# A change to a kernel

A Trainium2 kernel in Tile for eight cores. Each change is traced through the code before it is run; then its result is given, and at the end why.

## The inputs

From the reference program:

~~~python
D_MODEL = 1024
BATCH = 1
SEQ = 256
DEPTH = 4
N_MIXERS = 3
Q_BLOCK = 128
RMS_EPS = 1e-6
SB_HEADS = 16
SB_HEAD_DIM = D_MODEL // SB_HEADS
S5_GROUP = 16
S5_GROUPS = D_MODEL // S5_GROUP
S5_STATE = 64
S5_DT_MIN = 1e-3
S5_DT_MAX = 1e-1
MLA_HEADS = 16
MLA_NOPE = 64
MLA_ROPE = 32
MLA_V = 64
MLA_Q_RANK = 384
MLA_KV_RANK = 256
ROPE_THETA = 10000.0
D_FF = 2816
N_EXPERTS = 8
TOP_K = 2
D_FF_EXPERT = 1408
N_SB = (DEPTH + 2) // 3
N_S5 = (DEPTH + 1) // 3
N_MLA = DEPTH // 3
N_DENSE = (DEPTH + 1) // 2
N_MOE = DEPTH // 2
kernel_name = 'hybrid_stickbreak_s5_mla_moe_trunk'
~~~

The reference program's inputs, by name, type and shape, before any split over the cores:

~~~text
x: bfloat16 [1, 256, 1024]
norm_mix: bfloat16 [4, 1024]
norm_ffn: bfloat16 [4, 1024]
final_norm: bfloat16 [1024]
sb_w_qkv: bfloat16 [2, 1024, 3072]
sb_w_o: bfloat16 [2, 1024, 1024]
s5_lambda_re: bfloat16 [1, 64, 64]
s5_lambda_im: bfloat16 [1, 64, 64]
s5_log_dt: bfloat16 [1, 64]
s5_b_re: bfloat16 [1, 64, 64, 16]
s5_b_im: bfloat16 [1, 64, 64, 16]
s5_c_re: bfloat16 [1, 64, 16, 64]
s5_c_im: bfloat16 [1, 64, 16, 64]
s5_d: bfloat16 [1, 1024]
s5_w_glu: bfloat16 [1, 1024, 2048]
mla_w_in: bfloat16 [1, 1024, 672]
mla_q_norm: bfloat16 [1, 384]
mla_w_q_b: bfloat16 [1, 384, 1536]
mla_kv_norm: bfloat16 [1, 256]
mla_w_kv_b: bfloat16 [1, 256, 2048]
mla_w_o: bfloat16 [1, 1024, 1024]
ffn_w_gate_up: bfloat16 [2, 1024, 5632]
ffn_w_down: bfloat16 [2, 2816, 1024]
moe_w_router: bfloat16 [2, 1024, 8]
moe_b_router: bfloat16 [2, 8]
moe_w_gate_up: bfloat16 [2, 8, 1024, 2816]
moe_w_down: bfloat16 [2, 8, 1408, 1024]
~~~

## The kernel

This version passes the check below. Parts that the changes do not touch are left out, as marked.

~~~python
import math
import numpy as np
import ml_dtypes
import concourse.bass as bass
import concourse.tile as tile
from concourse import mybir
BF = mybir.dt.bfloat16
F32 = mybir.dt.float32
F16 = mybir.dt.float16
I32 = mybir.dt.int32
AF = mybir.ActivationFunctionType
OP = mybir.AluOpType
GROUPS = [list(range(8))]
# ... lines 14 to 16 left out
LNEXP, SILU, GELU = "natural_log_exp_and_others", "silu_and_others", "gelu_apprx_tanh_and_others"
# ... lines 18 to 46 left out
    cols["iota"] = np.tile(np.arange(1, 257, dtype=np.float32), (128, 1))
# ... lines 48 to 57 left out
    tau = np.concatenate([np.arange(9), [1], np.arange(7, -1, -1)]).astype(np.float32)
    off = np.concatenate([np.repeat(0.25, 9), [0.0], np.repeat(-0.25, 8)]).astype(np.float32)
    cols["tau"] = np.tile(tau, (128, 1))
# ... lines 61 to 63 left out
    ang = np.arange(256, dtype=np.float32)[:, None] * inv[None, :]
# ... lines 65 to 72 left out
class _Behind:
    def __init__(self, k, eng, after):
        self.k, self.eng, self.after = k, eng, after
    def __getattr__(self, name):
        f = getattr(self.eng, name)
        def g(*a, **kw):
            i = f(*a, **kw)
            self.k.dep(i, self.after, False)
            return i
        return g
class _K:
    def __init__(self, tc, ins, outs, stop=99):
        self.tc, self.nc, self.ins, self.outs, self.stop = tc, tc.nc, ins, outs, stop
        self.after = None
    def t(self, pool, shape, dt, name, tag=None, **kw):
        if name == "ffa":
            kw["bufs"] = 3
        if name in ("na", "L", "W", "ffs", "ffa32", "mqT", "mkT", "mlarr", "mlamx", "mlaP", "mlasm", "mlaPb", "mlaPT"):
            kw["bufs"] = 2
        return pool.tile(shape, dt, name=name, tag=tag or name, **kw)
    def ps(self, name):
        return self.psp.tile([128, 512], F32, name=name, tag="mm")
    def dep(self, inst, after, sync=True):
        cls = mybir.DependencyClass.Sync if sync else mybir.DependencyClass.NoSync
        self.tc.add_manual_dep(
            inst.ins, after.ins.name, mybir.DependencyInfo(cls, mybir.DependencyReason.DATA), reason="pace"
        )
    def rsqrt(self, out, in_, scale):
        self.nc.scalar.activation(out, in_, AF.Ln, scale=scale, bias=self.epst[0 : in_.shape[0], :])
        self.nc.scalar.activation(out, out, AF.Exp, scale=-0.5)
    def pre(self, name):
        return self.tc.keep_in_program_order(self.nc.scalar.preload_act_table_set(name))
    def load(self, out, in_):
        i = self.nc.sync.dma_start(out=out, in_=in_)
        if self.after is not None:
            self.dep(i, self.after)
        return i
    def exchange(self, dst, src, **kw):
        with self.tc.collective(replica_groups=GROUPS, shared_outs=[dst], sems=1) as cc:
            (recv,) = cc.sems
            inc = cc.remote_dma_broadcast_einops(dst, src, remote_sem=recv, **kw)
            self.xw = cc.wait_inc(recv, inc, acquire=[dst])
    def consts(self):
# ... lines 116 to 124 stand in the diff
            c[k] = T[:, o : o + v.shape[1]]
            o += v.shape[1]
        c["ident"] = c["ij"][:, 0:128]
        zz = self.t(cp, [128, 512], BF, "zero512")
        nc.vector.memset(zz[:], 0.0)
        c["zero512"], c["zeros"] = zz[:], zz[:, 0:128]
        on = self.t(cp, [128, 256], BF, "onesc")
        nc.gpsimd.memset(on[:, 0:128], 1.0)
        nc.gpsimd.memset(on[:, 128:256], -1.0)
        c["ones"], c["negones"] = on[:, 0:128], on[:, 128:256]
        of = self.t(cp, [1, 32], F32, "onesf")
        nc.gpsimd.memset(of[:], 1.0)
# ... lines 137 to 145 stand in the diff
        c["selw"] = sw[:]
        ff, rope, own = _const_f()
        arr = np.concatenate(list(ff.values()), 1).astype(np.float32)
        tf = nc.inline_tensor(arr, name="ctab_f")
        TF = self.t(cp, [128, arr.shape[1]], F32, "ctabf")
        self.load(TF[:], tf[:, :])
        o = 0
        for k, v in ff.items():
            c[k] = TF[:, o : o + v.shape[1]]
            o += v.shape[1]
    def consts3(self):
        nc, cp, c = self.nc, self.cp, self.c
        ff, rope, own = _const_f()
        rt = nc.inline_tensor(rope, name="ctab_rope")
        R = self.t(cp, [128, 512], F32, "rope")
# ... lines 161 to 163 left out
        self.ropeown = self.t(cp, [128, 64], F32, "ropeown")
        self.load(self.ropeown[64:96, :], ownt[bass.ds(self.pid, 1), :, :].rearrange("a p f -> (a p) f"))
        oht = nc.inline_tensor(np.eye(8, dtype=np.float32), name="ctab_oh")
        self.oneh = self.t(cp, [128, 8], F32, "oneh")
        self.load(self.oneh[:], oht[bass.ds(self.pid, 1), :].rearrange("a e -> (a e)").partition_broadcast(128))
    def warm(self, n, rhs):
        for _ in range(n):
            self.nc.tensor.matmul(
                self.wps[:, 0 : rhs.free_size()], lhsT=self.c["zeros"][0 : rhs.shape[0], :], rhs=rhs, start=True, stop=True
            )
    def pump(self, after, *closures):
        self.after = after
        for f in closures:
            f()
# ... lines 178 to 195 stand in the diff
        mm = nc.tensor.matmul(ps[:, 0:77], lhsT=self.gnat[:], rhs=self.c["ident"][0:77, 0:77], start=True, stop=True)
        self.dep(mm, self.pin, False)
        nc.vector.tensor_copy(self.g[:, 32:77], ps[:, 32:77])
    def gain(self, kind, l):
        o = {"mix": 8 * l, "ffn": 32 + 8 * l, "fin": 64}[kind]
        return self.g[:, o : o + 8]
    def start(self):
        nc, cp, ins, sp = self.nc, self.cp, self.ins, self.sp
# ... lines 204 to 228 stand in the diff
            ps = self.ps("htp")
            for j in range(2):
# ... lines 231 to 237 stand in the diff
            if k % 2:
# ... lines 239 to 246 stand in the diff
        ps = self.ps("xops")
        for k in range(8):
            mm = nc.tensor.matmul(
                ps[:, k * 32 : k * 32 + 32], lhsT=self.xo[:, k * 128 : k * 128 + 128], rhs=ident[0:32, 0:32], start=True, stop=True
# ... lines 251 to 253 left out
    def norm(self, g, f32=False, nxt=None):
        nc, sp = self.nc, self.sp
        x = self.x
        sq = self.t(sp, [128, 8, 32], BF, "sq")
        nc.vector.tensor_tensor(sq[:], x[:], x[:], op=OP.mult)
        xg = self.t(sp, [128, 8, 32], F32, "xg")
        nc.gpsimd.tensor_tensor(xg[:], x[:], g.unsqueeze(2).to_broadcast([128, 8, 32]), op=OP.mult)
        ps = self.ps("ssq")
        for k in range(8):
            nc.tensor.matmul(ps[:, 0:32], lhsT=self.c["ones"], rhs=sq[:, k, :], start=(k == 0), stop=(k == 7))
        self.warm(4, sq[:].rearrange("p k n -> p (k n)"))
        rs = self.t(sp, [128, 32], F32, "rs")
# ... lines 266 to 269 left out
        rb = rs[:].unsqueeze(1).to_broadcast([128, 8, 32])
        self.hop = nc.vector.tensor_tensor(h[:], xg[:], rb, op=OP.mult)
        if not f32:
            return h
# ... lines 274 to 279 stand in the diff
        self.exchange(
            hall[:].rearrange("p r k n -> p r (k n)"), h[:].rearrange("p k n -> p (k n)"), repeat="R p f -> S p R f"
        )
        return hall
    def reduce_add(self, pss, hook=None, warm=6):
        nc = self.nc
        part = self.t(self.hp, [128, 8, 8, 32], F16, "part")
        for j, ps in enumerate(pss):
            dst = part[:, :, 2 * j : 2 * j + 2, :].rearrange("p s k n -> p k s n")
            src = ps[:].rearrange("p (k s n) -> p k s n", k=2, s=8)
            if j % 2:
                nc.scalar.copy(dst, src)
            else:
                nc.vector.tensor_copy(dst, src)
# ... lines 294 to 307 stand in the diff
        nc = self.nc
        pss = []
        for j in range(4):
            ps = self.ps("opj")
            for q in range(2):
                m = 2 * j + q
                for i in range(nk):
                    mm = nc.tensor.matmul(
# ... lines 316 to 320 left out
                    )
# ... lines 322 to 328 stand in the diff
            self.pin = nc.tensor.matmul(
# ... lines 330 to 336 stand in the diff
                pt[:, b * 128 : b * 128 + 128], lhsT=vT[:, b * 128 : b * 128 + 128], rhs=self.c["ident"], start=True, stop=True
            )
# ... lines 339 to 345 stand in the diff
        kT = self.t(sp, [128, 256], F16, "kT")
        ps = self.ps("sbqk")
        for i in range(2):
            for k in range(8):
                m = nc.tensor.matmul(
                    ps[:, i * 256 : i * 256 + 256], lhsT=wq[:, k, i * 128 : i * 128 + 128], rhs=ht(k), start=(k == 0), stop=(k == 7)
# ... lines 352 to 360 stand in the diff
        L = [self.t(sp, [128, 384], F16, "L") for _ in R2]
        W = [self.t(sp, [128, 384], F16, "W") for _ in R2]
        na = [self.t(sp, [128, 384], F32, "na") for _ in R2]
        for hd in R2:
            nc.tensor.matmul(pz[hd][:, 0:384], lhsT=c["ident"], rhs=c["masksb"], start=True, stop=False)
# ... lines 366 to 383 left out
        po = self.ps("sbo")
        oT = self.t(sp, [128, 256], F16, "oT")
        for hd in R2:
            nc.tensor.matmul(po[hs[hd], 0:256], lhsT=v[:, 0, hs[hd]], rhs=W[hd][:, 0:256], start=True, stop=False)
# ... lines 388 to 395 stand in the diff
            ps = self.ps("ffg")
            for half in range(2):
                for k in range(8):
                    mm = nc.tensor.matmul(
                        ps[0:m, half * 256 : half * 256 + 256],
                        lhsT=gu[:, k, half * 352 + 128 * i : half * 352 + 128 * i + m],
                        rhs=hall[:, :, k, :],
                        start=(k == 0),
                        stop=(k == 7),
# ... lines 405 to 414 stand in the diff
        return self.out_proj([dn[0:m, i, :] for i, m in enumerate((128, 128, 96))], 3, acts)
    def moe(self, l, slot, pump, pump2):
# ... lines 417 to 447 stand in the diff
                nc.tensor.matmul(
                    pq[0:32, k * 128 : k * 128 + 128], lhsT=h[:, 4 * q + k, :], rhs=c["ident"], start=True, stop=True
                )
            if q:
# ... lines 452 to 503 stand in the diff
        for q in range(2):
            ps = self.ps("xs")
# ... lines 506 to 538 left out
            nc.tensor.matmul(pg[:, j * 128 : j * 128 + 128], lhsT=selg[:, j, :], rhs=c["ident"], start=True, stop=True)
        sgt = self.t(sp, [128, 256], F16, "selgt")
        nc.scalar.copy(sgt[:], pg[:, 0:256])
        dn = self.w[f"mdn{slot}"]
        y = self.t(self.hp, [128, 1024], F16, "moey", "recv")
        py = [self.ps("mdn") for _ in range(2)]
# ... lines 545 to 552 left out
        for q in range(4):
# ... lines 554 to 557 left out
            dst = part[:, :, 2 * q : 2 * q + 2, :].rearrange("p s k n -> p k s n")
            src = ps[:].rearrange("p (k s n) -> p k s n", k=2, s=8)
            if ch:
                V.tensor_tensor(dst, dst, src, op=OP.add)
            elif q % 2:
                self.act_last = nc.scalar.copy(dst, src)
            else:
# ... lines 565 to 571 stand in the diff
            ld(lam[:, 0, :], ins["s5_lambda_re"][0])
            ld(lam[:, 1, :], ins["s5_lambda_im"][0])
            ldt = T([128, 8], BF, "s5ldt")
            ld(ldt[:], ins["s5_log_dt"][0, :].partition_broadcast(128))
            b = T([128, 2, 8, 16], BF, "s5b")
            for i, nm in enumerate(("s5_b_re", "s5_b_im")):
                for q in range(2):
                    ld(b[64 * q : 64 * q + 64, i], ins[nm][0].rearrange("g p c -> p g c"))
            cn = T([128, 2, 64], BF, "s5cn")
            ld(cn[:, 0, :], ins["s5_c_re"][0].rearrange("g c p -> (g c) p"))
            ld(cn[:, 1, :], ins["s5_c_im"][0].rearrange("g c p -> (g c) p"))
            dn = T([8, 16], BF, "s5dn")
            ld(dn[:], ins["s5_d"][0, :].rearrange("(g c) -> g c", c=16))
            self.s5l = (T, lam, ldt, b, cn, dn)
# ... lines 586 to 601 stand in the diff
                    ps[:, 8 * i : 8 * i + 8], lhsT=lam2[:, i].rearrange("g a p -> g (a p)"), rhs=i8, start=True, stop=True
                )
                self.dep(mm, self.pin, False)
                nc.tensor.matmul(
                    ps[:, 64 + 128 * i : 192 + 128 * i],
                    lhsT=cn2[:, i].rearrange("g a p -> g (a p)"),
                    rhs=c["ident"],
                    start=True,
                    stop=True,
# ... lines 611 to 655 stand in the diff
            frac(ph[:], pht[:])
            self.s5a = (T, b, cc, ccn, dgd, lre, lim, ang, mag, m8, ph, frac)
    def s5_pre_b(self):
        nc, cp, ins, c = self.nc, self.cp, self.ins, self.c
        T, b, cc, ccn, dgd, lre, lim, ang, mag, m8, ph, frac = self.s5a
# ... lines 661 to 674 left out
        nc, cp, ins, c = self.nc, self.cp, self.ins, self.c
        T, b, cc, ccn, dgd, lre, lim, ang, mag, m8, ph, frac = self.s5a
# ... lines 677 to 780 left out
                    nc.tensor.matmul(ps[:, o : o + 128], lhsT=c["ident"], rhs=dgd[:, g, :], start=False, stop=True)
# ... lines 782 to 786 left out
    def s5(self, l, pump):
        nc, sp, c, V = self.nc, self.sp, self.c, self.nc.vector
# ... lines 789 to 792 left out
        py = self.ps("s5y")
# ... lines 794 to 807 left out
        fl = lambda a: a.rearrange("p g n -> p (g n)")
# ... lines 809 to 865 left out
        V.scalar_tensor_tensor(fl(m[:]), th[:], 1.0, pg[:, 0:256], op0=OP.add, op1=OP.mult)
        md = self.t(sp, [128, 8, 32], F16, "s5md")
        self.exchange(md[:], m[:], rearrange="R p S n -> S p R n")
# ... lines 869 to 875 stand in the diff
            for k in range(8):
# ... lines 877 to 879 left out
        for j in range(2):
            for k in range(8):
                nc.tensor.matmul(
# ... lines 883 to 885 left out
                    start=(k == 0),
# ... lines 887 to 893 stand in the diff
        pn = self.ps("mlan")
        for j in range(5):
            o = 0 if j < 3 else 32
            nc.tensor.matmul(pn[:, o : o + 32], lhsT=c["ones"], rhs=sq[:, j, :], start=(j in (0, 3)), stop=(j in (2, 4)))
        gq = self.g[:, 72:77]
        V.tensor_tensor(cc[:], cc[:], gq.unsqueeze(2).to_broadcast([128, 5, 32]), op=OP.mult)
        rs = self.t(sp, [128, 64], F32, "mlars")
        self.rsqrt(rs[:], pn[:, 0:64], 1.0)
        pay = self.mlapay
        V.tensor_tensor(pay[:, 0:3, :], cc[:, 0:3], rs[:, 0:32].unsqueeze(1).to_broadcast([128, 3, 32]), op=OP.mult)
# ... lines 904 to 910 stand in the diff
        wq, wqs, wkv, wo = self.w["wqb"], self.w["wqsw"], self.w["wkvb"], self.w["mlao"]
        rope = c["rope"].rearrange("p (a n) -> p a n", a=2)
        tr = lambda j: call[:, :, j, :].rearrange("p r n -> p n r")
        scale = 96.0 ** -0.5
        R2 = range(2)
        hs = [slice(64 * hd, 64 * hd + 64) for hd in R2]
        qT = [self.t(sp, [128, 256], F16, "mqT") for _ in R2]
        kT = [self.t(sp, [128, 256], F16, "mkT") for _ in R2]
        pq, pS, P, Pb, PT, sm = [], [], [], [], [], []
# ... lines 920 to 942 left out
            nc.tensor.matmul(p_[:, 0:384], lhsT=c["ident"], rhs=c["maskml"], start=True, stop=False)
# ... lines 944 to 983 left out
    def weights(self):
# ... lines 985 to 1000 stand in the diff
                self.load(
                    a[:, :, i * 352 : i * 352 + 352],
                    ins["ffn_w_gate_up"][s, :, bass.ds(pid * 352 + i * 2816, 352)].rearrange("(k p) c -> p k c", p=128),
                )
            b = T([128, 3, 1024], f"dn{s}", tag="dn")
# ... lines 1006 to 1016 stand in the diff
            nc.gpsimd.tensor_copy(bf[:], b[:])
            w[f"router{s}"], w[f"rbias{s}"] = f, bf
# ... lines 1019 to 1049 left out
        def moeg(s, k0, k1):
            gu = w.setdefault(f"mgu{s}", [])
            for k in range(k0, k1):
                a = self.mp.tile([128, 2816], BF, name=f"mgu{s}_{k}", tag=f"mgu{k}")
                for i in range(2):
                    self.load(
                        a[:, i * 1408 : i * 1408 + 1408],
                        ins["moe_w_gate_up"][s, 0, k * 128 : k * 128 + 128, i * 1408 : i * 1408 + 1408],
                    )
                gu.append(a)
        def moed(s, i0, i1):
# ... lines 1061 to 1063 left out
            for i in range(i0, i1, 2):
                e = min(i + 2, i1)
                self.load(b[:, i:e, :], ins["moe_w_down"][s, 0, i * 128 : e * 128, :].rearrange("(k p) c -> p k c", p=128))
# ... lines 1067 to 1084 stand in the diff
    def build(self):
        tc, nc = self.tc, self.nc
        self.pid = nc.sync.partition_id()
        with (
# ... lines 1089 to 1092 left out
            tc.sbuf_pool(name="hp", bufs=1) as self.hp,
            tc.psum_pool(name="psp", bufs=7) as self.psp,
# ... lines 1095 to 1105 stand in the diff
            nc.gpsimd.memset(self.zs[:], 0.0)
# ... lines 1107 to 1117 stand in the diff
                    self.s5_pre_a()
                    self.dep(self.pre(SILU), self.magop, False)
                    self.s5_pre_b()
                    self.pre(LNEXP)
# ... lines 1122 to 1133 stand in the diff
    def rest(self):
        early = self.wp
        with self.tc.sbuf_pool(name="late", bufs=1) as late:
# ... lines 1137 to 1145 left out
            if self.stop > 4:
# ... lines 1147 to 1153 stand in the diff
            if self.stop > 7:
# ... lines 1155 to 1162 stand in the diff
~~~

## The check

Each version is built for the chip and then run in the instruction-level simulator with its race detector on. The run must end, and the outputs must be finite and agree with the reference within bounds. A version can fail by a data race, a semaphore race, a deadlock, NaN or inf, wrong values, a read of memory that it has not written, or a refusal by the build. The simulator fills memory that was never written with NaN and refuses most reads of bytes that still belong to an earlier tile. Tile gives a tile its slot at its first write; tiles of one tag take their slots in the order in which the code first writes them, while other ready work may be reordered; a deadlock over slots is found when the kernel is built.

## Change 1, to the kernel above

~~~diff
--- before.py
+++ after.py
@@ -116,9 +116,10 @@
         nc, cp = self.nc, self.cp
         bfc = _const_bf()
         arr = np.concatenate(list(bfc.values()), 1).astype(ml_dtypes.bfloat16)
-        tb = nc.inline_tensor(arr, name="ctab_bf")
-        T = self.t(cp, [128, arr.shape[1]], BF, "ctab")
-        nc.scalar.dma_start(out=T[:], in_=tb[:, :])
+        t0 = nc.inline_tensor(np.ascontiguousarray(arr[:, 0:256]), name="ctab_id")
+        self.tb = nc.inline_tensor(np.ascontiguousarray(arr[:, 256:]), name="ctab_bf")
+        T = self.ctab = self.t(cp, [128, arr.shape[1]], BF, "ctab")
+        nc.scalar.dma_start(out=T[:, 0:256], in_=t0[:, :])
         o = 0
         self.c = c = {}
         for k, v in bfc.items():
@@ -137,9 +138,7 @@
         c["onesf"] = of[:]
     def consts2(self):
         nc, cp, c = self.nc, self.cp, self.c
-        idf = self.t(cp, [128, 128], F32, "identf")
-        nc.gpsimd.tensor_copy(idf[:], c["ident"])
-        c["identf"] = idf[:]
+        self.load(self.ctab[:, 256:], self.tb[:, :])
         sw = self.t(cp, [128, 8, 240], BF, "selw")
         nc.gpsimd.memset(sw[:], 0.0)
         nc.gpsimd.tensor_copy(sw[:, :, 112:128], c["ident"].rearrange("p (s c) -> p s c", s=8))
@@ -178,18 +177,18 @@
         self.after = None
     def gains(self):
         nc, cp, ins = self.nc, self.cp, self.ins
-        nat = self.t(cp, [77, 128], BF, "gnat")
-        L = lambda o, i: nc.scalar.dma_start(out=o, in_=i)
-        L(nat[0:32, :], ins["norm_mix"][:, :].rearrange("l (k p) -> (l k) p", p=128))
+        nat = self.gnat = self.t(cp, [77, 128], BF, "gnat")
+        nc.scalar.dma_start(out=nat[0:32, :], in_=ins["norm_mix"][:, :].rearrange("l (k p) -> (l k) p", p=128))
+        ps = self.ps("gps")
+        self.g = self.t(cp, [128, 77], F32, "gains")
+        nc.tensor.matmul(ps[:, 0:32], lhsT=nat[0:32, :], rhs=self.c["ident"][0:32, 0:32], start=True, stop=True)
+        nc.vector.tensor_copy(self.g[:, 0:32], ps[:, 0:32])
+    def gain_loads(self):
+        nat, ins = self.gnat, self.ins
         self.load(nat[32:64, :], ins["norm_ffn"][:, :].rearrange("l (k p) -> (l k) p", p=128))
         self.load(nat[64:72, :], ins["final_norm"][:].rearrange("(k p) -> k p", p=128))
         self.load(nat[72:75, :], ins["mla_q_norm"][0, :].rearrange("(k p) -> k p", p=128))
         self.load(nat[75:77, :], ins["mla_kv_norm"][0, :].rearrange("(k p) -> k p", p=128))
-        ps = self.ps("gps")
-        self.g = self.t(cp, [128, 77], F32, "gains")
-        nc.tensor.matmul(ps[:, 0:32], lhsT=nat[0:32, :], rhs=self.c["ident"][0:32, 0:32], start=True, stop=True)
-        nc.vector.tensor_copy(self.g[:, 0:32], ps[:, 0:32])
-        self.gnat = nat
     def gains2(self):
         nc = self.nc
         ps = self.ps("gps")
@@ -204,25 +203,24 @@
         big = self.t(self.mp, [128, 11, 1024], BF, "xbig", "mdn")
         xt, junk, xo = big[:, 0:2, :], big[:, 4:6, :], big[0:32, 6, :]
         xn = ins["x"][0, :, :].rearrange("(j p) d -> p j d", p=128)
-        self.load(xt[:, 0, :], xn[:, 0, :])
-        nc.scalar.dma_start(out=xt[:, 1, :], in_=xn[:, 1, :])
+        for j in range(2):
+            self.load(xt[:, j, :], xn[:, j, :])
         self.consts()
-        self.sbw(0)
         self.gains()
+        self.pre(LNEXP)
+        self.sbw(0, 0)
+        self.consts2()
+        self.sbw(0, 1)
         xr = ins["x"][0, :, :].rearrange("(n r) d -> r n d", r=8)
         self.load(xo, xr[bass.ds(self.pid, 1), :, :].rearrange("a n d -> (a n) d"))
         ident = self.c["ident"]
         ss = self.t(sp, [128, 2], F32, "ss0")
-        self.warm(11, self.c["zero512"])
-        nc.scalar.activation(junk[:, 1, :], xt[:, 1, :], AF.Square, accum_out=ss[:, 1:2])
+        self.warm(7, self.c["zero512"])
         nc.vector.scalar_tensor_tensor(
             junk[:, 0, :], xt[:, 0, :], 1.0, xt[:, 0, :], op0=OP.mult, op1=OP.mult, accum_out=ss[:, 0:1]
         )
+        nc.scalar.activation(junk[:, 1, :], xt[:, 1, :], AF.Square, accum_out=ss[:, 1:2])
         rs = self.t(sp, [128, 2], F32, "rs0")
-        self.rsqrt(rs[:], ss[:], 1.0 / 1024)
-        dg = self.t(sp, [128, 2, 128], F16, "diag0")
-        for j in range(2):
-            nc.vector.tensor_scalar(dg[:, j, :], ident, rs[:, j : j + 1], None, op0=OP.mult)
         hall = self.t(self.hp, [128, 8, 256], F16, "hall")
         g = self.gain("mix", 0)
         for k in range(8):
@@ -231,7 +229,7 @@
                 nc.tensor.matmul(
                     ps[:, j * 128 : j * 128 + 128],
                     lhsT=xt[:, j, k * 128 : k * 128 + 128],
-                    rhs=dg[:, j, :],
+                    rhs=ident,
                     start=True,
                     stop=True,
                 )
@@ -239,8 +237,23 @@
                 nc.scalar.activation(hall[:, k, :], ps[:, 0:256], AF.Copy, scale=g[:, k : k + 1])
             else:
                 nc.vector.tensor_scalar(hall[:, k, :], ps[:, 0:256], g[:, k : k + 1], None, op0=OP.mult)
+            if k == 3:
+                self.rsqrt(rs[:], ss[:], 1.0 / 1024)
+        dg = self.t(sp, [128, 2, 128], F16, "diag0")
+        for j in range(2):
+            nc.vector.tensor_scalar(dg[:, j, :], ident, rs[:, j : j + 1], None, op0=OP.mult)
+        self.dg0 = dg
         self.xo = xo
         return lambda k: hall[:, k, :]
+    def start_scale(self):
+        nc = self.nc
+        ps = self.ps("rs0b")
+        nc.tensor.matmul(
+            ps[:, 0:256], lhsT=self.c["ones"], rhs=self.dg0[:].rearrange("p j t -> p (j t)"), start=True, stop=True
+        )
+        rsb = self.t(self.sp, [128, 256], F32, "rs0b")
+        nc.scalar.copy(rsb[:], ps[:, 0:256])
+        return rsb[:]
     def own_residual(self):
         nc, cp, ident = self.nc, self.cp, self.c["ident"]
         self.x = self.t(cp, [128, 8, 32], F32, "xT")
@@ -274,6 +287,38 @@
         hf = self.t(sp, [128, 8, 32], F32, "hf")
         nc.vector.tensor_tensor(hf[:], xg[:], rb, op=OP.mult)
         return h, hf
+    def late_norm(self, g, nxt=None):
+        nc, sp = self.nc, self.sp
+        x = self.x
+        xg = self.t(sp, [128, 8, 32], F16, "h")
+        self.hop = nc.vector.tensor_tensor(xg[:], x[:], g.unsqueeze(2).to_broadcast([128, 8, 32]), op=OP.mult)
+        sq = self.t(sp, [128, 8, 32], BF, "sq")
+        nc.scalar.activation(sq[:], x[:], AF.Square)
+        ps = self.ps("ssq")
+        for k in range(8):
+            nc.tensor.matmul(ps[:, 0:32], lhsT=self.c["ones"], rhs=sq[:, k, :], start=(k == 0), stop=(k == 7))
+        rs = self.t(sp, [128, 32], F32, "rs")
+        self.rsqrt(rs[:], ps[:, 0:32], 1.0 / 1024)
+        if nxt is not None:
+            self.pre(nxt)
+        return xg, rs
+    def late_gather(self, g, nxt=None):
+        xg, rs = self.late_norm(g, nxt)
+        hall = self.t(self.hp, [128, 8, 8, 32], F16, "hall")
+        rall = self.t(self.hp, [128, 8, 32], F32, "rall")
+        self.warm(8, xg[:].rearrange("p k n -> p (k n)"))
+        self.exchange2(
+            (hall[:].rearrange("p r k n -> p r (k n)"), xg[:].rearrange("p k n -> p (k n)"), dict(repeat="R p f -> S p R f")),
+            (rall[:], rs[:], dict(repeat="R p f -> S p R f")),
+        )
+        return hall, rall
+    def exchange2(self, *xs):
+        with self.tc.collective(replica_groups=GROUPS, shared_outs=[x[0] for x in xs], sems=len(xs)) as cc:
+            incs = [
+                cc.remote_dma_broadcast_einops(dst, src, remote_sem=sem, **kw) for (dst, src, kw), sem in zip(xs, cc.sems)
+            ]
+            for (dst, _, _), sem, inc in zip(xs, cc.sems, incs):
+                self.xw = cc.wait_inc(sem, inc, acquire=[dst])
     def gather(self, h, kk=8):
         hall = self.t(self.hp, [128, 8, kk, 32], F16, "hall")
         self.warm(9, h[:].rearrange("p k n -> p (k n)"))
@@ -294,14 +339,16 @@
         if hook is not None:
             hook()
         self.reduce_part(part, warm)
-    def reduce_part(self, part, warm=6):
+    def reduce_part(self, part, warm=6, table=None):
         nc = self.nc
         recv = self.t(self.hp, [128, 8, 256], F16, "recv")
         self.exchange(recv[:], part[:].rearrange("p s k n -> p s (k n)"), rearrange="R p S f -> S p R f")
         self.warm(warm, part[:].rearrange("p s k n -> p (s k n)")[:, 0:512])
         ps = self.ps("rsum")
         for r in range(8):
-            nc.tensor.matmul(ps[:, 0:256], lhsT=self.c["ident"], rhs=recv[:, r, :], start=(r == 0), stop=(r == 7))
+            mm = nc.tensor.matmul(ps[:, 0:256], lhsT=self.c["ident"], rhs=recv[:, r, :], start=(r == 0), stop=(r == 7))
+            if r == 0 and table is not None:
+                self.dep(self.pre(table), mm)
         xf = self.x[:].rearrange("p k n -> p (k n)")
         nc.vector.tensor_tensor(xf, xf, ps[:, 0:256], op=OP.add)
     def out_proj(self, w, nk, rhs):
@@ -322,7 +369,7 @@
             pss.append(ps)
         self.last_mm = mm
         return pss
-    def values(self, pairs):
+    def values(self, pairs, scale=None):
         nc, sp = self.nc, self.sp
         ps = self.ps("vT")
         for i, (w, r) in enumerate(pairs):
@@ -330,7 +377,10 @@
                 ps[:, 0:256], lhsT=w, rhs=r, start=(i == 0), stop=(i == len(pairs) - 1)
             )
         vT = self.t(sp, [128, 256], F16, "vTs")
-        nc.scalar.copy(vT[:], ps[:, 0:256])
+        if scale is None:
+            nc.scalar.copy(vT[:], ps[:, 0:256])
+        else:
+            nc.vector.tensor_tensor(self.tv(vT[:], scale), self.tv(ps[:, 0:256], scale), scale, op=OP.mult)
         pt = self.ps("vt2")
         for b in range(2):
             nc.tensor.matmul(
@@ -339,7 +389,9 @@
         v = self.t(sp, [128, 2, 128], F16, "v")
         nc.vector.tensor_copy(v[:].rearrange("p b d -> p (b d)"), pt[:, 0:256])
         return v
-    def sb(self, ht, slot, pump):
+    def tv(self, a, scale):
+        return a if len(scale.shape) == 2 else a.rearrange("p (n r) -> p n r", r=8)
+    def sb(self, ht, scale, slot, pump):
         nc, sp, c = self.nc, self.sp, self.c
         wq, wo = self.w[f"sbqkv{slot}"], self.w[f"sbo{slot}"]
         qT = self.t(sp, [128, 256], F16, "qT")
@@ -352,9 +404,13 @@
                 )
                 if i == k == 0:
                     self.pump(m, *pump)
-        nc.scalar.activation(qT[:], ps[:, 0:256], AF.Copy, scale=0.125)
-        nc.vector.tensor_copy(kT[:], ps[:, 256:512])
-        v = self.values([(wq[:, k, 256:384], ht(k)) for k in range(8)])
+        if scale is None:
+            scale = self.start_scale()
+        nc.vector.scalar_tensor_tensor(
+            self.tv(qT[:], scale), self.tv(ps[:, 0:256], scale), 0.125, scale, op0=OP.mult, op1=OP.mult
+        )
+        nc.vector.tensor_tensor(self.tv(kT[:], scale), self.tv(ps[:, 256:512], scale), scale, op=OP.mult)
+        v = self.values([(wq[:, k, 256:384], ht(k)) for k in range(8)], scale)
         hs = [slice(64 * hd, 64 * hd + 64) for hd in range(2)]
         R2 = range(2)
         pz = [self.ps("sbz") for _ in R2]
@@ -388,8 +444,9 @@
             nc.tensor.matmul(po[hs[hd], 128:256], lhsT=v[:, 1, hs[hd]], rhs=W[hd][:, 256:384], start=False, stop=True)
         nc.vector.tensor_copy(oT[:], po[:, 0:256])
         return self.out_proj([wo[:]], 1, [oT[:].rearrange("p (n r) -> p r n", r=8)])
-    def ffn(self, hall, slot, pump):
+    def ffn(self, hall, rall, slot, pump):
         nc, sp = self.nc, self.sp
+        rv = rall[:].rearrange("p r n -> p (r n)")
         gu, dn = self.w[f"gu{slot}"], self.w[f"dn{slot}"]
         acts = []
         for i, m in enumerate((128, 128, 96)):
@@ -405,10 +462,14 @@
                     )
                     if i == half == k == 0:
                         self.pump(mm, *pump)
-            s = self.t(sp, [128, 256], F32, "ffs")
-            nc.scalar.activation(s[0:m], ps[0:m, 0:256], AF.Silu)
+            t = self.t(sp, [128, 256], F32, "ffs")
+            nc.vector.tensor_tensor(t[0:m], ps[0:m, 0:256], rv[0:m], op=OP.mult)
+            s = self.t(sp, [128, 256], F16, "vTs")
+            nc.scalar.activation(s[0:m], t[0:m], AF.Silu)
+            u = self.t(sp, [128, 256], F16, "qT")
+            nc.vector.tensor_tensor(u[0:m], ps[0:m, 256:512], rv[0:m], op=OP.mult)
             a = self.t(sp, [128, 256], F16, "ffa")
-            fm = nc.vector.tensor_tensor(a[0:m], ps[0:m, 256:512], s[0:m], op=OP.mult)
+            fm = nc.vector.tensor_tensor(a[0:m], u[0:m], s[0:m], op=OP.mult)
             self.ffm = getattr(self, "ffm", []) + [fm]
             acts.append(a[0:m])
         self.pre(LNEXP)
@@ -417,31 +478,22 @@
         nc, sp, c, V = self.nc, self.sp, self.c, self.nc.vector
         x, g = self.x, self.gain("ffn", l)
         fl = lambda a: a.rearrange("p k n -> p (k n)")
+        h = self.t(sp, [128, 8, 32], F16, "h")
+        V.tensor_tensor(h[:], x[:], g.unsqueeze(2).to_broadcast([128, 8, 32]), op=OP.mult)
         sq = self.t(sp, [128, 8, 32], BF, "sq")
-        V.tensor_tensor(sq[:], x[:], x[:], op=OP.mult)
-        xg = self.t(sp, [128, 8, 32], F32, "xg")
-        nc.gpsimd.tensor_tensor(xg[:], x[:], g.unsqueeze(2).to_broadcast([128, 8, 32]), op=OP.mult)
+        nc.scalar.activation(sq[:], x[:], AF.Square)
+        wr = self.w[f"router{slot}"]
+        pl = self.ps("rt")
+        for k in range(8):
+            nc.tensor.matmul(pl[0:32, 0:8], lhsT=x[:, k, :], rhs=wr[:, k, :], start=(k == 0), stop=(k == 7))
         pt = self.ps("ssqt")
         for k in range(8):
             nc.tensor.matmul(pt[0:32, 0:1], lhsT=sq[:, k, :], rhs=c["ones"][:, 0:1], start=(k == 0), stop=(k == 7))
-        ps = self.ps("ssq")
-        for k in range(8):
-            nc.tensor.matmul(ps[:, 0:32], lhsT=c["ones"], rhs=sq[:, k, :], start=(k == 0), stop=(k == 7))
         rt = self.t(sp, [32, 1], F32, "rst")
-        rs = self.t(sp, [128, 32], F32, "rs")
-        nc.scalar.activation(rt[:], pt[0:32, 0:1], AF.Ln, scale=1.0 / 1024, bias=self.epst[0:32, :])
-        nc.scalar.activation(rs[:], ps[:, 0:32], AF.Ln, scale=1.0 / 1024, bias=self.epst[:, :])
-        nc.scalar.activation(rt[:], rt[:], AF.Exp, scale=-0.5)
-        nc.scalar.activation(rs[:], rs[:], AF.Exp, scale=-0.5)
-        wr = self.w[f"router{slot}"]
-        pl = self.ps("rt")
-        for k in range(8):
-            nc.tensor.matmul(pl[0:32, 0:8], lhsT=xg[:, k, :], rhs=wr[:, k, :], start=(k == 0), stop=(k == 7))
-        h = self.t(sp, [128, 8, 32], F16, "h")
-        V.tensor_tensor(h[:], xg[:], rs[:].unsqueeze(1).to_broadcast([128, 8, 32]), op=OP.mult)
+        self.rsqrt(rt[:], pt[0:32, 0:1], 1.0 / 1024)
         lg = self.t(sp, [32, 8], F32, "lg")
         V.scalar_tensor_tensor(lg[:], pl[0:32, 0:8], rt[:], self.w[f"rbias{slot}"][:], op0=OP.mult, op1=OP.add)
-        ht = self.t(sp, [32, 1032], F16, "ht")
+        ht = self.t(sp, [32, 1024], F16, "ht")
         for q in range(2):
             pq = self.ps("http")
             for k in range(4):
@@ -452,52 +504,54 @@
                 nc.scalar.copy(ht[:, 512:1024], pq[0:32, :])
             else:
                 V.tensor_copy(ht[:, 0:512], pq[0:32, :])
+        pay = self.t(sp, [32, 8, 3], F32, "rpay")
         top = self.t(sp, [32, 8], F32, "top")
         V.max(top[:], lg[:])
         nv = self.t(sp, [32, 1], F32, "rnv")
         V.tensor_scalar(nv[:], top[:, 0:1], -1.0, None, op0=OP.mult)
         ex = self.t(sp, [32, 8], F32, "rex")
         nc.scalar.activation(ex[:], lg[:], AF.Exp, bias=nv[:])
-        pm = self.t(sp, [32, 8], F32, "rpm")
+        V.tensor_copy(pay[:, :, 2], rt[:].to_broadcast([32, 8]))
         rsum = self.t(sp, [32, 1], F32, "rrs")
-        V.scalar_tensor_tensor(pm[:], lg[:], top[:, 1:2], ex[:], op0=OP.is_ge, op1=OP.mult, accum_out=rsum[:])
-        V.reciprocal(rsum[:], rsum[:])
-        V.tensor_scalar(ht[:, 1024:1032], pm[:], rsum[:], None, op0=OP.mult)
+        V.scalar_tensor_tensor(pay[:, :, 0], lg[:], top[:, 1:2], ex[:], op0=OP.is_ge, op1=OP.mult, accum_out=rsum[:])
+        V.tensor_copy(pay[:, :, 1], rsum[:].to_broadcast([32, 8]))
         self.pre(SILU)
-        hall = self.t(self.hp, [128, 2, 1032], F16, "hall")
-        self.exchange(hall[:], ht[:], repeat="R (j p) f -> S (R p) j f", sizes=dict(p=16))
-        self.warm(10, fl(h[:]))
-        gall = self.t(sp, [128, 2, 8], F32, "gall")
-        V.tensor_tensor(gall[:], hall[:, :, 1024:1032], self.oneh[:].unsqueeze(1).to_broadcast([128, 2, 8]), op=OP.mult)
+        hall = self.t(self.hp, [128, 2, 1024], F16, "hall")
+        gr = self.t(self.hp, [128, 2, 3], F32, "rall")
+        self.exchange2(
+            (hall[:], ht[:], dict(repeat="R (j p) f -> S (R p) j f", sizes=dict(p=16))),
+            (gr[:], pay[:], dict(rearrange="R (j p) S f -> S (R p) j f", sizes=dict(p=16))),
+        )
+        self.warm(16, fl(h[:]))
+        m = self.t(sp, [128, 2], BF, "gm")
+        V.tensor_scalar(m[:], gr[:, :, 0], 0.0, None, op0=OP.is_gt)
         ge = self.t(sp, [128, 2], F32, "ge")
-        V.tensor_reduce(ge[:], gall[:], axis=mybir.AxisListType.X, op=OP.add)
-        m = self.t(sp, [128, 2], BF, "gm")
-        V.tensor_scalar(m[:], ge[:], 0.0, None, op0=OP.is_gt)
         pc = self.ps("cnt")
         nc.tensor.matmul(pc[:, 0:2], lhsT=c["triu"], rhs=m[:], start=True, stop=False)
         nc.tensor.matmul(pc[:, 1:2], lhsT=c["ones"], rhs=m[:, 0:1], start=False, stop=True)
         cm = self.t(sp, [128, 2], F32, "gcm")
         V.tensor_tensor(cm[:], pc[:, 0:2], m[:], op=OP.mult)
+        V.reciprocal(ge[:], gr[:, :, 1])
+        V.tensor_tensor(ge[:], ge[:], gr[:, :, 0], op=OP.mult)
         pn = self.ps("cntn")
         for j in range(2):
             nc.tensor.matmul(pn[0:1, 0:1], lhsT=c["ones"][:, 0:1], rhs=m[:, j : j + 1], start=(j == 0), stop=(j == 1))
         part = self.t(self.hp, [128, 8, 8, 32], F16, "part")
-        self.moe_chunk(slot, 0, hall, cm, ge, part, pump, pump2)
+        self.moe_chunk(slot, 0, hall, cm, ge, gr, part, pump, pump2)
         ci = self.t(sp, [1, 1], I32, "gci")
         V.tensor_copy(ci[:], pn[0:1, 0:1])
         E = mybir.EngineType
         n = nc.values_load(ci[0:1, 0:1], engines=[E.PE, E.DVE, E.Activation, E.Pool], min_val=0, max_val=256)
         with self.tc.If(n > 128, preferred_fallthrough_block=False):
-            self.moe_chunk(slot, 1, hall, cm, ge, part, (), ())
-        self.dep(nc.scalar.preload_act_table_set(LNEXP), self.act_last, False)
-        self.reduce_part(part)
-    def moe_chunk(self, slot, ch, hall, cm, ge, part, pump, pump2):
+            self.moe_chunk(slot, 1, hall, cm, ge, gr, part, (), ())
+        self.reduce_part(part, 0, LNEXP)
+    def moe_chunk(self, slot, ch, hall, cm, ge, gr, part, pump, pump2):
         nc, sp, c, V = self.nc, self.sp, self.c, self.nc.vector
         iota = c["iota"][:, 128 * ch : 128 * ch + 128]
         sel = self.t(sp, [128, 2, 128], F16, "sel")
         selg = self.t(sp, [128, 2, 128], F16, "selg")
         for j in range(2):
-            V.tensor_scalar(sel[:, j, :], iota, cm[:, j : j + 1], None, op0=OP.is_equal)
+            V.tensor_scalar(sel[:, j, :], iota, cm[:, j : j + 1], gr[:, j, 2:3], op0=OP.is_equal, op1=OP.mult)
         for j in range(2):
             nc.gpsimd.tensor_scalar(selg[:, j, :], iota, cm[:, j : j + 1], ge[:, j : j + 1], op0=OP.is_equal, op1=OP.mult)
         xs = self.t(self.hp, [128, 8, 128], F16, "xsel")
@@ -565,7 +619,12 @@
                 V.tensor_copy(dst, src)
     def s5_loads(self, pp):
         nc, cp, ins, c = self.nc, self.cp, self.ins, self.c
-        ld = lambda o, i: nc.gpsimd.dma_start(out=o, in_=i)
+        first = []
+        def ld(o, i):
+            d = nc.gpsimd.dma_start(out=o, in_=i)
+            if not first:
+                self.dep(d, self.after)
+            first.append(d)
         if True:
             T = lambda shape, dt, name: pp.tile(shape, dt, name=name)
             lam = T([8, 2, 64], BF, "s5lam")
@@ -586,16 +645,17 @@
     def s5_pre_a(self):
         nc, cp, ins, c = self.nc, self.cp, self.ins, self.c
         T, lam, ldt, b, cn, dn = self.s5l
+        V, A = _Behind(self, nc.vector, self.pin), _Behind(self, nc.scalar, self.pin)
         if True:
             i8 = c["ident"][0:8, 0:8]
             lam2 = T([8, 2, 2, 64], BF, "s5lam2")
-            nc.vector.tensor_copy(lam2[:, :, 0, :], lam[:])
-            nc.vector.tensor_copy(lam2[:, :, 1, :], lam[:])
+            V.tensor_copy(lam2[:, :, 0, :], lam[:])
+            V.tensor_copy(lam2[:, :, 1, :], lam[:])
             cn2 = T([128, 2, 2, 64], BF, "s5cn2")
-            nc.vector.tensor_copy(cn2[:, :, 0, :], cn[:])
-            nc.vector.tensor_copy(cn2[:, :, 1, :], cn[:])
+            V.tensor_copy(cn2[:, :, 0, :], cn[:])
+            V.tensor_copy(cn2[:, :, 1, :], cn[:])
             dn2 = T([8, 8, 16], BF, "s5dn2")
-            nc.vector.tensor_copy(dn2[:], dn[:].unsqueeze(1).to_broadcast([8, 8, 16]))
+            V.tensor_copy(dn2[:], dn[:].unsqueeze(1).to_broadcast([8, 8, 16]))
             ps = self.ps("s5p0")
             for i in range(2):
                 mm = nc.tensor.matmul(
@@ -611,45 +671,45 @@
                 )
             nc.tensor.matmul(ps[:, 16:24], lhsT=dn2[:].rearrange("g s c -> g (s c)"), rhs=i8, start=True, stop=True)
             sm = T([128, 24], F32, "s5sm")
-            nc.vector.tensor_copy(sm[:], ps[:, 0:24])
+            V.tensor_copy(sm[:], ps[:, 0:24])
             cc = T([128, 2, 8, 16], F32, "s5cc")
-            nc.scalar.mul(cc[:].rearrange("p i g c -> p (i g c)"), ps[:, 64:320], 1.0 / 16)
+            A.mul(cc[:].rearrange("p i g c -> p (i g c)"), ps[:, 64:320], 1.0 / 16)
             ccn = T([128, 2, 8, 16], F32, "s5ccn")
-            nc.scalar.mul(ccn[:].rearrange("p i g c -> p (i g c)"), ps[:, 64:320], -1.0 / 16)
+            A.mul(ccn[:].rearrange("p i g c -> p (i g c)"), ps[:, 64:320], -1.0 / 16)
             dgd = T([128, 8, 128], F16, "s5dgd")
             for g in range(8):
-                nc.scalar.activation(dgd[:, g, :], c["ident"], AF.Copy, scale=sm[:, 16 + g : 17 + g])
+                A.activation(dgd[:, g, :], c["ident"], AF.Copy, scale=sm[:, 16 + g : 17 + g])
             lre, lim, dsc = sm[:, 0:8], sm[:, 8:16], sm[:, 16:24]
             dt = T([128, 8], F32, "s5dt")
-            nc.scalar.activation(dt[:], ldt[:], AF.Exp)
+            A.activation(dt[:], ldt[:], AF.Exp)
             magl = T([128, 8], F32, "s5magl")
-            nc.vector.tensor_tensor(magl[:], lre, dt[:], op=OP.mult)
+            V.tensor_tensor(magl[:], lre, dt[:], op=OP.mult)
             f1 = T([128, 8], F32, "s5f1")
-            nc.vector.tensor_tensor(f1[:], lim, dt[:], op=OP.mult)
-            nc.vector.tensor_scalar(f1[:], f1[:], 1.0 / (2 * math.pi), None, op0=OP.mult)
+            V.tensor_tensor(f1[:], lim, dt[:], op=OP.mult)
+            V.tensor_scalar(f1[:], f1[:], 1.0 / (2 * math.pi), None, op0=OP.mult)
             MAGIC = 12582912.0
             def frac(a, tmp):
-                nc.vector.tensor_scalar(tmp, a, MAGIC, None, op0=OP.add)
-                nc.vector.tensor_scalar(tmp, tmp, MAGIC, None, op0=OP.subtract)
-                nc.vector.tensor_tensor(a, a, tmp, op=OP.subtract)
+                V.tensor_scalar(tmp, a, MAGIC, None, op0=OP.add)
+                V.tensor_scalar(tmp, tmp, MAGIC, None, op0=OP.subtract)
+                V.tensor_tensor(a, a, tmp, op=OP.subtract)
             t8 = T([128, 8], F32, "s5t8")
             frac(f1[:], t8[:])
             ang = T([128, 8, 18], F32, "s5ang")
             tmp = T([128, 8, 18], F32, "s5tmp")
             tau = c["tau"].unsqueeze(1).to_broadcast([128, 8, 18])
-            nc.vector.tensor_tensor(ang[:], f1[:].unsqueeze(2).to_broadcast([128, 8, 18]), tau, op=OP.mult)
-            nc.vector.tensor_tensor(ang[:], ang[:], c["off"].unsqueeze(1).to_broadcast([128, 8, 18]), op=OP.add)
+            V.tensor_tensor(ang[:], f1[:].unsqueeze(2).to_broadcast([128, 8, 18]), tau, op=OP.mult)
+            V.tensor_tensor(ang[:], ang[:], c["off"].unsqueeze(1).to_broadcast([128, 8, 18]), op=OP.add)
             frac(ang[:], tmp[:])
             mag = T([128, 8, 18], F32, "s5mag")
-            nc.vector.tensor_tensor(mag[:], magl[:].unsqueeze(2).to_broadcast([128, 8, 18]), tau, op=OP.mult)
-            self.magop = nc.scalar.activation(mag[:], mag[:], AF.Exp)
+            V.tensor_tensor(mag[:], magl[:].unsqueeze(2).to_broadcast([128, 8, 18]), tau, op=OP.mult)
+            self.magop = A.activation(mag[:], mag[:], AF.Exp)
             m8 = T([128, 8], F32, "s5m8")
-            nc.scalar.activation(m8[:], magl[:], AF.Exp, scale=8.0)
+            A.activation(m8[:], magl[:], AF.Exp, scale=8.0)
             ph = T([128, 8, 32], F32, "s5ph")
             f8 = T([128, 8], F32, "s5f8")
-            nc.vector.tensor_scalar(f8[:], f1[:], 8.0, None, op0=OP.mult)
+            V.tensor_scalar(f8[:], f1[:], 8.0, None, op0=OP.mult)
             frac(f8[:], t8[:])
-            nc.vector.tensor_tensor(
+            V.tensor_tensor(
                 ph[:], f8[:].unsqueeze(2).to_broadcast([128, 8, 32]), c["niota"].unsqueeze(1).to_broadcast([128, 8, 32]), op=OP.mult
             )
             pht = T([128, 8, 32], F32, "s5pht")
@@ -869,7 +929,7 @@
         V.scalar_tensor_tensor(self.x[:], md[:], 0.5, self.x[:], op0=OP.mult, op1=OP.add)
     def mla(self, l, pump):
         nc, sp, c, V = self.nc, self.sp, self.c, self.nc.vector
-        h = self.norm(self.gain("mix", l))
+        h, rx = self.late_norm(self.gain("mix", l))
         win, wsw = self.w["win"], self.w["winsw"]
         ps = self.ps("mlac")
         for j in range(5):
@@ -887,7 +947,13 @@
                     stop=(k == 7),
                 )
         cc = self.t(sp, [128, 5, 32], F32, "mlacc")
-        V.tensor_copy(cc[:].rearrange("p j n -> p (j n)"), ps[:, 0:160])
+        rope1 = self.t(sp, [128, 2, 32], F32, "mlar0")
+        V.tensor_tensor(
+            rope1[64:96], self.ropeown[64:96, :].rearrange("p (a n) -> p a n", a=2), rx[64:96, :].unsqueeze(1).to_broadcast([32, 2, 32]), op=OP.mult
+        )
+        V.tensor_tensor(
+            cc[:], ps[:, 0:160].rearrange("p (j n) -> p j n", j=5), rx[:].unsqueeze(1).to_broadcast([128, 5, 32]), op=OP.mult
+        )
         sq = self.t(sp, [128, 5, 32], BF, "mlasq")
         V.scalar_tensor_tensor(sq[:, 0:3], cc[:, 0:3], 1.0 / 384, cc[:, 0:3], op0=OP.mult, op1=OP.mult)
         V.scalar_tensor_tensor(sq[:, 3:5], cc[:, 3:5], 1.0 / 256, cc[:, 3:5], op0=OP.mult, op1=OP.mult)
@@ -904,7 +970,7 @@
         V.tensor_tensor(pay[:, 3:5, :], cc[:, 3:5], rs[:, 32:64].unsqueeze(1).to_broadcast([128, 2, 32]), op=OP.mult)
         r1 = self.t(sp, [128, 2, 32], F32, "mlar1")
         V.tensor_tensor(
-            r1[64:96].rearrange("p a n -> p (a n)"), ps[64:96, 160:224], self.ropeown[64:96, :], op=OP.mult
+            r1[64:96].rearrange("p a n -> p (a n)"), ps[64:96, 160:224], rope1[64:96].rearrange("p a n -> p (a n)"), op=OP.mult
         )
         V.tensor_tensor(pay[64:96, 5, :], r1[64:96, 0, :], r1[64:96, 1, :], op=OP.add)
         call = self.gather(pay, 6)
@@ -985,16 +1051,17 @@
         nc, ins, pid = self.nc, self.ins, self.pid
         self.w = w = {}
         T = lambda shape, name, dt=BF, tag=None: self.wp.tile(shape, dt, name=name, tag=tag or name)
-        def sbw(s):
-            a = T([128, 8, 384], f"sbqkv{s}", tag="sbqkv")
-            for i in range(3):
-                self.load(
-                    a[:, :, i * 128 : i * 128 + 128],
-                    ins["sb_w_qkv"][s, :, bass.ds(pid * 128 + i * 1024, 128)].rearrange("(k p) c -> p k c", p=128),
-                )
-            b = T([128, 1024], f"sbo{s}", tag="sbo")
-            self.load(b[:], ins["sb_w_o"][s])
-            w[f"sbqkv{s}"], w[f"sbo{s}"] = a, b
+        def sbw(s, part=None):
+            if part in (None, 0):
+                a = w[f"sbqkv{s}"] = T([128, 8, 384], f"sbqkv{s}", tag="sbqkv")
+                for i in range(3):
+                    self.load(
+                        a[:, :, i * 128 : i * 128 + 128],
+                        ins["sb_w_qkv"][s, :, bass.ds(pid * 128 + i * 1024, 128)].rearrange("(k p) c -> p k c", p=128),
+                    )
+            if part in (None, 1):
+                b = w[f"sbo{s}"] = T([128, 1024], f"sbo{s}", tag="sbo")
+                self.load(b[:], ins["sb_w_o"][s])
         def ffw(s):
             a = T([128, 8, 704], f"gu{s}", tag="gu")
             for i in range(2):
@@ -1006,11 +1073,12 @@
             for i, m in enumerate((128, 128, 96)):
                 self.load(b[0:m, i, :], ins["ffn_w_down"][s, 128 * i : 128 * i + m, :])
             w[f"gu{s}"], w[f"dn{s}"] = a, b
-        def router(s):
+        def router(s, l):
             a = T([128, 8, 8], f"routerb{s}")
             self.load(a[:], ins["moe_w_router"][s].rearrange("(k p) e -> p k e", p=128))
             f = T([128, 8, 8], f"router{s}", F32)
-            nc.gpsimd.tensor_copy(f[:], a[:])
+            g = self.gain("ffn", l).unsqueeze(2).to_broadcast([128, 8, 8])
+            nc.gpsimd.tensor_tensor(f[:], a[:], g, op=OP.mult)
             b = T([32, 8], f"rbiasb{s}")
             self.load(b[:], ins["moe_b_router"][s, :].partition_broadcast(32))
             bf = T([32, 8], f"rbias{s}", F32)
@@ -1067,18 +1135,30 @@
         self.sbw, self.ffw, self.router, self.glu, self.mlaw, self.moeg, self.moed = sbw, ffw, router, glu, mla, moeg, moed
     def finish(self):
         nc, sp, c = self.nc, self.sp, self.c
-        h = self.norm(self.gain("fin", 0))
+        x, g = self.x, self.gain("fin", 0)
+        h = self.t(sp, [128, 8, 32], F16, "h")
         if self.stop < 8:
-            nc.vector.tensor_copy(h[:], self.x[:])
+            nc.vector.tensor_copy(h[:], x[:])
+        else:
+            nc.vector.tensor_tensor(h[:], x[:], g.unsqueeze(2).to_broadcast([128, 8, 32]), op=OP.mult)
+        sq = self.t(sp, [128, 8, 32], BF, "sq")
+        nc.scalar.activation(sq[:], x[:], AF.Square)
+        pt = self.ps("ssqt")
+        for k in range(8):
+            nc.tensor.matmul(pt[0:32, 0:1], lhsT=sq[:, k, :], rhs=c["ones"][:, 0:1], start=(k == 0), stop=(k == 7))
+        rt = self.t(sp, [32, 1], F32, "rst")
+        self.rsqrt(rt[:], pt[0:32, 0:1], 1.0 / 1024)
+        if self.stop < 8:
+            nc.vector.memset(rt[:], 1.0)
         ot = self.t(sp, [32, 1024], BF, "ot")
         for j in range(2):
             ps = self.ps("fin")
             for k in range(4):
                 nc.tensor.matmul(ps[0:32, k * 128 : k * 128 + 128], lhsT=h[:, 4 * j + k, :], rhs=c["ident"], start=True, stop=True)
             if j:
-                nc.scalar.copy(ot[:, 512:1024], ps[0:32, :])
+                nc.scalar.activation(ot[:, 512:1024], ps[0:32, :], AF.Copy, scale=rt[:])
             else:
-                nc.vector.tensor_copy(ot[:, 0:512], ps[0:32, :])
+                nc.vector.tensor_scalar(ot[:, 0:512], ps[0:32, :], rt[:], None, op0=OP.mult)
         oall = self.t(self.mp, [32, 8, 1024], BF, "oall", "mdn")
         self.exchange(oall[:], ot[:], repeat="R p f -> S p R f")
         nc.sync.dma_start(out=self.outs[0][0].rearrange("(n r) d -> n r d", r=8), in_=oall[:])
@@ -1095,11 +1175,10 @@
         ):
             self.epst = self.t(self.cp, [128, 1], F32, "epst")
             nc.vector.memset(self.epst[:], EPS)
-            self.pre(LNEXP)
             self.wps = self.psp.tile([128, 512], F32, name="wps", tag="warm", bufs=1)
             self.weights()
             ht = self.start()
-            self.consts2()
+            self.gain_loads()
             self.zc = self.t(self.cp, [128, 8, 33], F16, "zc")
             self.zs = self.t(self.cp, [128, 8, 33], F16, "zs")
             nc.gpsimd.memset(self.zc[:], 0.0)
@@ -1107,11 +1186,10 @@
             self.mlapay = self.t(self.cp, [128, 6, 32], F16, "mlapay")
             nc.gpsimd.memset(self.mlapay[:], 0.0)
             with tc.tile_pool(name="s5pre", bufs=1) as pp:
-                self.s5_loads(pp)
                 self.ffw(0)
                 self.glu()
                 self.moeg(0, 0, 1)
-                pss = self.sb(ht, 0, ())
+                pss = self.sb(ht, None, 0, [lambda: self.s5_loads(pp)])
                 self.own_residual()
                 self.gains2()
                 def s5ab():
@@ -1122,12 +1200,11 @@
                 self.reduce_add(pss, s5ab)
                 f = lambda fn, *a: (lambda: fn(*a))
                 if self.stop > 1:
-                    h = self.norm(self.gain("ffn", 0), nxt=SILU)
+                    hall, rall = self.late_gather(self.gain("ffn", 0), nxt=SILU)
                     self.pin = self.hop
-                    hall = self.gather(h)
                     self.ffn_x = self.xw
                     pss = self.ffn(
-                        hall, 0, [f(self.moeg, 0, 1, 6), f(self.router, 0), f(self.router, 1), self.consts3]
+                        hall, rall, 0, [f(self.moeg, 0, 1, 6), f(self.router, 0, 1), f(self.router, 1, 3), self.consts3]
                     )
                     self.reduce_add(pss, self.s5_pre_c, 0)
             self.rest()
@@ -1147,7 +1224,7 @@
                 self.reduce_add(self.mla(2, [f(self.ffw, 1), f(self.sbw, 1)]))
             if self.stop > 5:
                 self.reduce_add(
-                    self.ffn(self.gather(self.norm(self.gain("ffn", 2), nxt=SILU)), 1, [f(self.moeg, 1, 0, 4)])
+                    self.ffn(*self.late_gather(self.gain("ffn", 2), nxt=SILU), 1, [f(self.moeg, 1, 0, 4)])
                 )
             if self.stop > 6:
                 self.reduce_add(self.sb_l3())
@@ -1155,8 +1232,8 @@
                 self.moe(3, 1, [f(self.moed, 1, 0, 11)], [])
             self.finish()
     def sb_l3(self):
-        hall = self.gather(self.norm(self.gain("mix", 3)))
+        hall, rall = self.late_gather(self.gain("mix", 3))
         ht = lambda k: hall[:, :, k, :].rearrange("p r n -> p n r")
-        return self.sb(ht, 1, [lambda: self.moeg(1, 4, 8)])
+        return self.sb(ht, rall[:].rearrange("p r n -> p n r"), 1, [lambda: self.moeg(1, 4, 8)])
 def kernel(tc, ins, outs):
     _K(tc, ins, outs).build()
~~~

### Trace

1. Hunks in order.
- consts/consts2: table load split at column 256 of `ctab`; `identf` dropped.
- gains/gain_loads: rows 32 to 77 of `gnat` load after `start`.
- start, start_scale: raw x transposed with `ident`; `dg0`, tag `rs0b`.
- late_norm, late_gather, exchange2: tags `h`, `sq`, `rs`, `hall`, new `rall`; two semaphores in one collective.
- reduce_part: optional table preload after the first sum matmul.
- values, sb, tv: scale applied after projection.
- ffn: `rall` scaling, tags `ffs`, `vTs`, `qT`.
- moe, moe_chunk: `rpay` [32,8,3], `hall` [128,2,1024], `gr` in tag `rall`; `sel` times `gr[:, j, 2:3]`.
- s5_loads, s5_pre_a: pacing edges.
- mla: `rx`, `mlar0`. weights: split `sbw`, gain folded into the router.
- finish: scale at evacuation. build/rest: call order.

2. Does anything read `ctab` columns before their load? `T[:, 0:256]` comes from `t0`; `c["ident"] = c["ij"][:, 0:128]` needs `ij` to be the first entry, and its definition is left out; the name `ctab_id` and the width 256 match it. `self.ctab[:, 256:]` loads in `consts2`, called in `start` before `sb` reads `masksb`. Constants `zeros` and `ones` are memset elsewhere. Printed readers all use `c["ident"]`, none `identf`; left-out lines cannot be checked.

3. Gains. The first matmul reads `nat[0:32, :]`, loaded on the line above, and fills `g[:, 0:32]`. `gains2` reads `self.gnat[:]`, all 77 rows, after `sb`; `gain_loads` runs straight after `start`, and its rows 32:64, 64:72, 72:75, 75:77 cover the rest. `router` reads `gain("ffn", 1)`, columns 40 to 47, and for l=3 columns 56 to 63. It is called from the pump of `ffn`, after `gains2` has written columns 32 to 76. Covered.

4. Is the late scale of layer 0 right? For k=0 the bank gets xᵀ for j=0 in columns 0:128 and j=1 in 128:256; k=3 and k=7 are alike. `hall` holds x·g. `start_scale` multiplies an all-ones lhsT with the two diagonals: column t sums to the single value rs[t], on every partition. `rsb` is thus [128,256] in the token order of `hall`. Q takes `0.125 * scale`, K and V take `scale`; token is the free axis in each, so the products match normalised inputs. Each of these reads one PSUM and one SBUF tensor, within the limit the Trainium skill sets of one PSUM tensor input. `rs` is written at k == 3, before `dg` reads it.

5. Does layer 3 use the right order? `ht` is `p n r`, so token = 8n + r; the scale is `rall` rearranged `p r n -> p n r`, shape [128,32,8], and `tv` views the other side as `(n r)` with r=8. Token 9 is n=1, r=1 on both sides.

6. exchange2: can one wait be met by the other transfer's increments? `sems=len(xs)` gives two semaphores, `zip(xs, cc.sems)` gives each transfer its own, and each wait names its own with `acquire=[dst]`. Readers of `rall` follow the second wait, readers of `hall` the first. Both destinations are in `shared_outs`, so early writes from a peer fall under the same protocol as `exchange`. Sources [128,256] and [128,32] fit [128,8,256] and [128,8,32].

7. moe payload. Is all of `rpay` written before sending? Slot 2 gets rt, slot 0 the masked exponentials, slot 1 the sum: 24 values on 32 partitions. `R (j p) S f -> S (R p) j f` with p=16 sends expert S's three numbers to core S, partition 16R+p, the same row order as `hall`. `m` is `gr0 > 0`; `ge` is reciprocal of the sum times the exponential. `sel` carries rt, so gathered x·g rows come out normalised; `selg` carries only the gate. Logits: x with gain folded into `wr`, times rt, plus bias; both matmul operands are F32, as before. `cm` and `gr` share a dtype as pointer scalars. The `rall` slot is sized to its larger tile, 1,024 bytes.

8. ffn: `rv` is `(r n)`; the matmul's `hall[:, :, k, :]` streams r then n. For m = 128, 128, 96 the slices `[0:m]` agree. `s` and `u` die at `fm`, so reuse of `vTs` and `qT` over three trips only waits on `fm`. The three `ffa` slots hold all live acts. No slot cycle appears.

9. mla: `cc` = ps·rx before the squares, as normalised inputs would give. The rope columns 160:224 are multiplied by `rope1`, cos and sin each times rx; `ropeown` starts at partition 64, as do `rx[64:96]` and the output. `rope1` is filled on [64:96] only and read there only.

10. Tables. Is Ln ever run under a wrong set? In moe, `pre(LNEXP)` now waits with Sync on the r == 0 sum matmul, which needs `recv`, hence finished `part`; the activations of both chunks lie behind that. Square and Copy are not anchors; the Trainium skill says cheap functions are in every set, naming relu, copy, identity and abs, and leaves Square unnamed, though both versions use it beside LNEXP. In ffn, SILU follows the rsqrt, and LNEXP follows the last Silu.

11. s5 edges: `s5_loads` runs inside `pump`, so `self.after` is matmul m; `s5_pre_a` runs in the reduce hook, when `self.pin` was set by `values`. Every edge points to earlier work: no cycle. `self.pin = self.hop` is now the x·g product, already issued.

12. finish: `rt` [32,1] scales rows that are tokens after the transpose; partitions 0 to 31 match. Halves 0:512 and 512:1024 are both written. SBUF growth is about 1 KiB each for `rs0b` and `rall` plus small tiles, against 512 bytes freed by `identf`; no total can be formed.

13. Weighing: the riskiest new access is the second destination of `exchange2`, closed by `cc.wait_inc(sem, inc, acquire=[dst])` with its own semaphore. The remaining doubt is in left-out lines (the order of `ij`, any use of `identf`). No fault follows from the printed lines, so the forecast is that it passes.

Verdict before the run: it passes the check (chance of passing: 77 in 100).

### Result

The version passed the check.

## Why change 1 passed

A near version read memory that it had not written, or went out of bounds:

~~~text
concourse.bass_interp.WorkerFailure: Worker process crashed during simulation: 1 (exit code 1), 2 (exit code 1), 3 (exit code 1), 4 (exit code 1), 5 (exit code 1), 6 (exit code 1), 7 (exit code 1), 8 (exit code 1)
Worker 1 raised RuntimeError: Attempt to read data for sbuf tensor rpay_1055 (id: 146) accessed memory that's partially uninitialized
(The other workers' errors are in this exception's `raised`, and on stderr.)
~~~

From that version to this one:

~~~diff
--- before.py
+++ after.py
@@ -505,5 +505,5 @@
             else:
                 V.tensor_copy(ht[:, 0:512], pq[0:32, :])
-        pay = self.t(sp, [32, 8, 4], F32, "rpay")
+        pay = self.t(sp, [32, 8, 3], F32, "rpay")
         top = self.t(sp, [32, 8], F32, "top")
         V.max(top[:], lg[:])
@@ -518,5 +518,5 @@
         self.pre(SILU)
         hall = self.t(self.hp, [128, 2, 1024], F16, "hall")
-        gr = self.t(self.hp, [128, 2, 4], F32, "rall")
+        gr = self.t(self.hp, [128, 2, 3], F32, "rall")
         self.exchange2(
             (hall[:], ht[:], dict(repeat="R (j p) f -> S (R p) j f", sizes=dict(p=16))),
@@ -532,5 +532,6 @@
         cm = self.t(sp, [128, 2], F32, "gcm")
         V.tensor_tensor(cm[:], pc[:, 0:2], m[:], op=OP.mult)
-        V.tensor_tensor(ge[:], gr[:, :, 0], gr[:, :, 1], op=OP.divide)
+        V.reciprocal(ge[:], gr[:, :, 1])
+        V.tensor_tensor(ge[:], ge[:], gr[:, :, 0], op=OP.mult)
         pn = self.ps("cntn")
         for j in range(2):
~~~

The near version broke at the moe payload. The tile `rpay` is filled slot by slot and then sent whole by `(gr[:], pay[:], dict(rearrange="R (j p) S f -> S (R p) j f", sizes=dict(p=16)))`. The send reads every byte of the source, whether or not a receiver uses it.

Three lines write it: `V.tensor_copy(pay[:, :, 2], rt[:].to_broadcast([32, 8]))`, the `scalar_tensor_tensor` into `pay[:, :, 0]`, and `V.tensor_copy(pay[:, :, 1], rsum[:].to_broadcast([32, 8]))`. The passing tile is `[32, 8, 3]`, so slots 0, 1 and 2 are all 24 values on each of 32 partitions.

The near version declared `[32, 8, 4]`. The lines that differ add no write of slot 3, so 8 of 32 values per partition were unwritten. Its message names `rpay_1055` as "partially uninitialized", which fits the send of `pay[:]`; the message does not name the reading instruction, but the send is the only line in `moe` that reads `pay`. The rule, that a read of unwritten bytes fails, comes from the check's description and the message.

The near diff also replaces `op=OP.divide` by `V.reciprocal` and a multiply. The message says nothing of it, and the near version with only that line kept is not run.

The trace in hindsight. The forecast was right. Step 7 decided it: it asked "Is all of `rpay` written before sending?" and counted 24 values on 32 partitions, which recounts as 8 × 3. Step 13 ranked the second destination of `exchange2` as riskiest; the near run shows that the source's coverage was the place that broke, and step 7 had closed it.



Step 2 rested on left-out lines for the place of `ij` and other uses of `identf`; step 10 on the left-out activations of the chunks. The pass settles for the simulator that no read of unwritten `ctab` columns and no missing `identf` stops the run. It does not settle the activation sets on the chip.

To carry over. When a change packs several values into one tile and sends the whole tile to other cores, check that the written slots cover the declared shape, padding included, even where no receiver reads the padding.
